# A change to a kernel

A Trainium2 kernel in raw Bass. Each change is traced through the code before it is run; then its result is given, and at the end why.

## The inputs

From the reference program:

~~~python
D_MODEL = 1024
BATCH = 1
SEQ = 256
DEPTH = 1
HEAD_DIM = 64
BLK = 128
A_GROUPS = ((128, 1), (512, 4), (2048, 16))
A_HEADS = 4
B_Q_HEADS = 8
B_KV_HEADS = 2
B_WINDOW = 128
C_HEADS = 4
N_BRANCH = 3
NUM_BUCKETS = 32
MAX_DISTANCE = max(w for w, _ in A_GROUPS)
D_FF = 4 * D_MODEL
CONV_WIDTH = 3
EPS = 1e-6
A_WIDTH = A_HEADS * HEAD_DIM
B_WIDTH = B_Q_HEADS * HEAD_DIM
C_WIDTH = C_HEADS * HEAD_DIM
B_GROUP = B_Q_HEADS // B_KV_HEADS
N_A_GROUP_HEADS = len(A_GROUPS) * A_HEADS
N_BIAS_HEADS = N_A_GROUP_HEADS + B_Q_HEADS
A_QKV_COLS = 3 * N_A_GROUP_HEADS * HEAD_DIM
B_Q_COLS = B_WIDTH
B_KV_COLS = 2 * B_KV_HEADS * HEAD_DIM
C_QKV_COLS = 3 * C_WIDTH
GATE_COLS = N_BRANCH * D_MODEL
OFF_B_Q = A_QKV_COLS
OFF_B_KV = OFF_B_Q + B_Q_COLS
OFF_C = OFF_B_KV + B_KV_COLS
OFF_GATE = OFF_C + C_QKV_COLS
IN_COLS = OFF_GATE + GATE_COLS
SCALE = HEAD_DIM ** -0.5
DEPTH_2 = 2
NA_HEADS = 8
GQA_Q_HEADS = 8
GQA_KV_HEADS = 2
GRID_W = 64
NA_WIN_ROWS = 8
NA_WIN_COLS = 16
def setup_inputs(seed=0):
    out = dict(first_inputs(seed))
    for name, value in second_inputs(seed + 1).items():
        if name != "x":
            out[name + "_2"] = value
    return out
def setup_inputs(seed=0):
    import zlib
    import numpy as np
    out = dict(_drawn_inputs(seed))
    spreads = {}
    factors = {'sinks': 4.972,
     'conv_b': 3.249,
     'norm_mix_2': 8.0,
     'gate_bias_2': 8.0,
     'qk_norm_2': 8.0,
     'na_rpb_2': 6.713,
     'swa_sink_2': 8.0,
     'norm_ffn_2': 8.0}
    for name, (base, spread) in spreads.items():
        noise = np.random.default_rng([zlib.crc32(name.encode()), seed]).standard_normal(out[name].shape)
        drawn = base * np.exp(spread * noise) if base else spread * noise
        out[name] = __import__('jax').numpy.asarray(drawn.astype(out[name].dtype))
    for name, factor in factors.items():
        out[name] = (out[name] * factor).astype(out[name].dtype)
    return out
~~~

## The kernel

This version passes the check below. Parts that the changes do not touch are left out, as marked.

~~~python
from contextlib import ExitStack, contextmanager
from itertools import product as product_of, zip_longest
import numpy as np
import concourse.bass as bass
from concourse import mybir
F32 = mybir.dt.float32
F32R = mybir.dt.float32r
BF16 = mybir.dt.bfloat16
U32 = mybir.dt.uint32
ACT = mybir.ActivationFunctionType
ALU = mybir.AluOpType
AX = mybir.AxisListType
# ... lines 13 to 62 left out
PH = 8
# ... lines 64 to 92 left out
def wait_alone(eng, sem, value, passed):
    eng.wait_ge(sem, value)
    eng.sem_inc(passed, 1)
class Chain:
    def __init__(self, eng, sem):
        self.eng, self.sem, self.base, self.n = eng, sem, 0, 0
# ... lines 99 to 103 left out
    def link(self, ins):
        self.step(ins)
        self.sync()
# ... lines 107 to 113 left out
        before = self.base + self.n
# ... lines 115 to 119 left out
def view(ap, *dims):
    return bass.AP(tensor=ap.tensor, offset=ap.offset, ap=[list(ap.ap[0])] + [list(d) for d in dims])
def build(nc, x_in, wstream, consts, bands, par1, par2, na_bias, experts, out):
    ctx = ExitStack()
    with ctx:
        def sb(name, shape, dt=F32):
            return ctx.enter_context(nc.sbuf_tensor(name, shape, dt))
        def sem(name):
            return ctx.enter_context(nc.semaphore(name))
# ... lines 129 to 136 left out
        SMALL = sb("small", [P, 512])
# ... lines 138 to 152 left out
        before = CONST[:, C_BM:C_BM + S]
# ... lines 154 to 200 left out
        negm, sums, rsum = ([SMALL[:, at + 8 * turn:at + 8 * turn + 8] for turn in range(2)] for at in (224, 240, 256))
# ... lines 202 to 211 left out
        tsq, tshare, tstd, trstd, eps_col = SMALL[:, 320:323], SMALL[:, 324:325], SMALL[:, 326:328], SMALL[:, 328:330], SMALL[:, 330:331]
        fsq, fshare, fstd, frstd = SMALL[:, 332:336], SMALL[:, 336:338], SMALL[:, 338:340], SMALL[:, 340:342]
        HB = D // 2
        def bank(b, n=1):
            return ps[:, b * 512:(b + n) * 512]
        def two(t, b):
            return t[:, 2 * b:2 * b + 2, :].rearrange("p c n -> p (c n)")
        x0_loaded, x1_loaded, ident_loaded, const_loaded, par1_loaded, bias_loaded = sem("x0_loaded"), sem("x1_loaded"), sem("ident_loaded"), sem("const_loaded"), sem("par1_loaded"), sem("bias_loaded")
        w_landed = [sem(f"w_landed{i}") for i in range(SLOTS)]
        held_landed = [sem(f"held_landed{i}") for i in PQ_HELD]
        half_done, squares1 = sem("half_done"), sem("squares1")
        w_hi, w_lo = sem("w_hi"), sem("w_lo")
        gates_on = sem("gates_on")
        heads_hi, heads_lo, mt_hi, mt_lo = sem("heads_hi"), sem("heads_lo"), sem("mt_hi"), sem("mt_lo")
        ff_prod, ff_hi = sem("ff_prod"), sem("ff_hi")
        proj_taken = sem("proj_taken")
        lproj_taken = sem("layer_proj_taken")
        merged = sem("merged")
        wo_taken = sem("wo_taken")
        br_taken = sem("branch_taken")
        zeroed = sem("zeroed")
# ... lines 233 to 241 stand in the diff
        out_stored = sem("out_stored")
        gains1_loaded, gains2_loaded, par2_loaded, na_loaded = sem("gains1_loaded"), sem("gains2_loaded"), sem("par2_loaded"), sem("na_loaded")
        qk_normed, turned_parts = sem("qk_normed"), sem("turned_parts")
        qksq_ready, qkvar_ready, qkstd_ready, qk_ready = sem("qksq_ready"), sem("qkvar_ready"), sem("qkstd_ready"), sem("qk_ready")
        sq_early, var_early = sem("squares_early"), sem("variance_early")
        sc_done, sc_ready = sem("sc_done"), sem("sc_ready")
        topd_ready, texp_ready, routed, gates_ready = sem("topd_ready"), sem("texp_ready"), sem("routed"), sem("gates_ready")
        g_landed = [sem(f"g_landed{i}") for i in range(RING)]
        slot_used = [sem(f"slot_used{i}") for i in range(RING)]
        dots_ready, gelu_ready, w_ready, diag_ready = sem("dots_ready"), sem("gelu_ready"), sem("w_ready"), sem("diag_ready")
        acc_ready = sem("acc_ready")
        first_query, first_scored, first_taken = sem("first_query"), sem("first_scored"), sem("first_taken")
        first_rows = sem("first_rows")
        x_left = sem("x_left_half")
        tile_squared, tile_share, tile_root, tile_rstd, tile_diag = sem("tile_squared"), sem("tile_left_share"), sem("tile_root"), sem("tile_rstd"), sem("tile_diag")
        tile_turned, turned_hi, turned_lo = sem("tile_turned"), sem("tile_turned_hi"), sem("tile_turned_lo")
        pool_passed, dve_passed = sem("pool_waits_passed"), sem("dve_waits_passed")
        class Norm:
            def __init__(self, name):
                self.sq = sem(name + "_squares")
                self.var = sem(name + "_var")
                self.std = sem(name + "_std")
                self.rstd = sem(name + "_rstd")
                self.hn = sem(name + "_normed")
                self.xp = sem(name + "_transposed")
                self.hi = sem(name + "_hi")
                self.hT = sem(name + "_hT")
# ... lines 269 to 293 left out
        def norm_dve_rstd(dve, nm, l, split=None):
# ... lines 295 to 304 left out
            nc.vector.reciprocal(rstd, std).then_inc(nm.rstd, 1)
# ... lines 306 to 354 left out
        def norm_dve_post(dve, ch, nm, gained, split=None):
# ... lines 356 to 383 left out
        def tile_scaled(dve, l, t):
            dve.wait_ge(tile_root, l * TT + t + 1)
            nc.vector.reciprocal(trstd[:, t:t + 1], tstd[:, t:t + 1]).then_inc(tile_rstd, 1)
# ... lines 387 to 410 left out
        def split_hi(act, n, at=0):
# ... lines 412 to 421 left out
        def split_lo(dve, n, at=0):
# ... lines 423 to 425 left out
        def split_pe(pe, n, at=0):
# ... lines 427 to 429 left out
        class At:
            def __init__(self, i, halves, held_turns=0):
                self.layer, self.halves, self.landed = i, i * halves, i * (16 * (halves // SLOTS - held_turns))
# ... lines 433 to 440 left out
        def group_fm(pe, g, b, at=0, parts=(range(KC),), also=None, done=0):
# ... lines 442 to 452 left out
        def half_fm(pe, n, b, h, at=0):
# ... lines 454 to 457 left out
        def half_tok(pe, n, b, h, at=0, also=None):
            if h == 0:
                nc.tensor.matmul(bank(b), ZERO[:, 0:P], ZERO[:, :], start=True, stop=False)
            w = split_pe(pe, n, at)
            for t in range(TT):
                for c in range(h * HC, (h + 1) * HC):
                    if also and t == 0:
                        also(c)
                    ins = product(ps[:, b * 512 + t * GC:b * 512 + (t + 1) * GC], feat(c, t * P, P), cols(w, c % HC * GC, GC),
                                  False, c == KC - 1 and t == TT - 1)
            ins.then_inc(half_done, 1)
        def group_tok(pe, g, b, at=0, also=None):
            for h in range(2):
                half_tok(pe, 2 * g + h, b, h, at, also)
        def pair_tok(pe, n, b, at, also=None):
            for i in range(4):
                w = split_pe(pe, n + i, at)
                if also:
                    also(i)
                for t in range(TT):
                    for c in (2 * i, 2 * i + 1):
# ... lines 479 to 486 stand in the diff
                self.lows = 0
                for b in batches:
                    b.turns = turns_of(b)
                    self.lows += len(b.turns) - 1
                    b.low = self.lows
        class Batch:
            def __init__(self, at, fill, rows, width, q, col, kind, bias=None, sink=None):
                self.at, self.fill, self.rows, self.width, self.q, self.col = at, fill, rows, width, q, col
                self.kind, self.bias, self.sink = kind, bias, sink
                self.n = len(rows)
                self.wide = width + (sink is not None)
                self.blocks = self.n * width // P
                self.copies = -(-self.blocks // 4)
                self.fills = self.copies + 1
                self.values = fill + self.copies
                self.turn = at % 2
                self.direct = False
                self.L = LG[self.turn][:, 0:self.n * self.wide].rearrange("p (n w) -> p n w", n=self.n)
                self.ps = ps[:, 0:self.n * width].rearrange("p (n w) -> p n w", n=self.n)
        def turns_of(b):
            places = []
            for r, (pieces, _) in enumerate(b.rows):
                at = r * b.width
# ... lines 510 to 513 left out
            for side in product_of((0, HD), repeat=4):
# ... lines 515 to 517 left out
                plans.append((sum(max(len(low), len(high)) for low, high in halves), len(halves), halves))
            best = min(plans, key=lambda plan: plan[:2])
            return [[x for pair in zip_longest(low, high) for x in pair if x] for low, high in best[2]]
        def scores_pe(pe, A, b, l=0):
            if b.at:
                pe.wait_ge(A.logits, l * A.batches + b.at)
            for turn, places in enumerate(b.turns):
                if turn:
                    ins.then_inc(A.low, 1)
                    pe.wait_ge(A.low, l * A.lows + b.low)
                for _, at, q, k in places:
                    ins = nc.tensor.matmul(ps[:, at:at + k.shape[-1]], q, k, start=True, stop=True)
            ins.then_inc(A.scores, 1)
        def transposes_pe(pe, A, fill, sources, l, fills=None):
            for f in fills or range(-(-len(sources) // 4)):
                n = fill + f
                if n >= 2:
                    pe.wait_ge(A.pTt, l * A.fills + n - 1)
                for j, src in enumerate(sources[4 * f:4 * f + 4]):
                    ins = nc.tensor.transpose(ps[:, (4 + n % 2) * 512 + j * P:(4 + n % 2) * 512 + (j + 1) * P], src, ident)
                ins.then_inc(A.pTr, 1)
        def transposed_dve(dve, A, fill, count, dst, l, fills=None):
            for f in fills or range(-(-count // 4)):
                n, m = fill + f, min(4, count - 4 * f)
                dve.wait_ge(A.pTr, l * A.fills + n + 1)
                nc.vector.tensor_copy(dst[:, 4 * f * P:(4 * f + m) * P], ps[:, (4 + n % 2) * 512:(4 + n % 2) * 512 + m * P]).then_inc(A.pTt, 1)
        def probs_pe(pe, A, b, fills, l=0):
            per = b.width // P
            far = (min(4 * fills[-1] + 4, b.blocks) - 1) // per >= b.n // 2
            pe.wait_ge(A.probs, 2 * (l * A.batches + b.at) + (2 if far else 1))
            transposes_pe(pe, A, b.fill, [b.L[:, r, k * P:(k + 1) * P] for r in range(b.n) for k in range(per)], l, fills)
        def values_pe(pe, A, b, l=0):
            per = b.width // P
            out = bank(4 + b.values % 2)
            for j in range(b.n // 2):
                pe.wait_ge(A.pTt, l * A.fills + b.fill + max(b.copies - 1, -(-(2 * j + 2) * per // 4)))
                for k in range(per):
                    for side in range(2):
                        r = 2 * j + side
                        ins = nc.tensor.matmul(out[side * HD:(side + 1) * HD, j * P:(j + 1) * P], b.rows[r][1][k], PT[:, r * per + k, :],
                                               start=k == 0, stop=k == per - 1)
            ins.then_inc(A.pTr, 1)
        def logits_dve(dve, ch, A, b, l=0):
            if b.sink is not None:
                ch.step(nc.vector.tensor_copy(b.L[:, :, b.width:], b.sink.unsqueeze(2)))
            dve.wait_ge(A.scores, l * A.batches + b.at + 1)
            src, dst, bias = b.ps, b.L[:, :, 0:b.width], b.bias
            if len(bias.shape) == 3 and bias.shape[1] != b.n:
                src = ps[:, 0:b.n * b.width].rearrange("p (n w) -> p n w", n=bias.shape[1])
                dst = LG[b.turn][:, 0:b.n * b.width].rearrange("p (n w) -> p n w", n=bias.shape[1])
            ch.link(nc.vector.scalar_tensor_tensor(out=dst, in0=src, scalar=SCALE, in1=bias,
                                                   op0=ALU.mult, op1=ALU.add))
            nc.vector.tensor_reduce(negm[b.turn][:, 0:b.n], b.L, AX.X, ALU.max, negate=True).then_inc(A.logits, 1)
        def probs_act(act, A, b, half, l=0):
            if half == 0:
                act.wait_ge(A.logits, l * A.batches + b.at + 1)
# ... lines 574 to 588 stand in the diff
            return slice(b.col // P, b.col // P + b.n // 2), slice(b.q * P, (b.q + 1) * P)
        def heads_out(b):
            return bank(4 + b.values % 2)[:, 0:b.n * HD].rearrange("p (c n) -> p c n", n=P)
        def heads_act(act, A, b, l=0):
            act.wait_ge(A.pTr, l * A.fills + b.values + 1)
            nc.scalar.activation(FH[:, *heads_of(b)], heads_out(b), ACT.Copy).then_inc(heads_hi, 1)
        def heads_dve(dve, ch, A, b, l=0):
            if b.direct:
                dve.wait_ge(heads_hi, A.hi_before + l * (A.early + 2) + A.early + b.direct)
                nc.vector.tensor_tensor(FL[:, *heads_of(b)], heads_out(b), FH[:, *heads_of(b)], ALU.subtract).then_inc(A.pTt, 1)
            else:
                dve.wait_ge(A.pTr, l * A.fills + b.values + 1)
                nc.vector.tensor_copy(OT[:, *heads_of(b)], heads_out(b)).then_inc(A.pTt, 1)
        beta, keeps = LG, HN
        def stick_act(act, A, b):
            act.wait_ge(A.scores, b.at + 1)
            n = b.n * b.width
            nc.scalar.activation(beta[b.turn][:, 0:n], ps[:, 0:n], ACT.Sigmoid, scale=SCALE)
            nc.scalar.activation(keeps[:, b.turn, 0:n], ps[:, 0:n], ACT.Sigmoid, scale=-SCALE).then_inc(A.logits, 1)
        def stick_dve(dve, ch, A, b):
            n, w = b.n * b.width, b.width
            prod = Y.rearrange("p t d -> p (t d)")[:, 8:8 + b.n * (w + 1)].rearrange("p (n w) -> p n w", n=b.n)
            zeros = Y.rearrange("p t d -> p (t d)")[:, 1100:1100 + w]
            ch.step(nc.vector.memset(prod[:, :, w:], 1.0))
            ch.step(nc.vector.memset(zeros, 0.0))
            dve.wait_ge(A.logits, b.at + 1)
            k3 = keeps[:, b.turn, 0:n].rearrange("p (n w) -> p n w", n=b.n)
            mask = not_before[:, S - w:S]
            ch.link(nc.vector.tensor_tensor(k3, k3, view(mask, [0, b.n], [1, w]), ALU.max))
            for r in range(b.n):
                ch.step(nc.vector.tensor_tensor_scan(prod[:, r, 0:w][:, ::-1], k3[:, r, ::-1], zeros, 1.0,
                                                     ALU.mult, ALU.add))
            ch.sync()
# ... lines 622 to 627 stand in the diff
        def heads_parts(eng, A, b, l=0):
            for f in range(A.early):
                if eng is nc.scalar:
                    eng.wait_ge(A.pTt, l * A.fills + b.fill)
                    nc.scalar.activation(two(FH, f), two(OT, f), ACT.Copy).then_inc(heads_hi, 1)
                else:
                    eng.wait_ge(heads_hi, A.hi_before + l * (A.early + 2) + f + 1)
                    nc.vector.tensor_tensor(two(FL, f), two(OT, f), two(FH, f), ALU.subtract).then_inc(heads_lo, 1)
        def early_branch_pe(pe, A, b, g0, chunks, l=0, at=0):
            pe.wait_ge(heads_lo, A.lo_before + l * A.early + -(-len(chunks) // 2))
            for h in range(2):
                first_branch(pe, 2 * g0 + h, 0, h, chunks, at)
        def first_branch(pe, n, b, h, chunks, at):
            w = split_pe(pe, n, at)
            for c in chunks:
                product(ps[:, b * 512 + h * S:b * 512 + (h + 1) * S], cols(w, c * P, P), feat(c, 0, S), c == chunks[0], c == chunks[-1])
        def branches_pe(pe, A, fill, g0, parts, l=0, at=0):
            pe.wait_ge(heads_lo, A.lo_before + (l + 1) * A.early)
            pe.wait_ge(A.pTt, l * A.fills + fill)
            for g in range(BR):
                if g >= 2:
                    pe.wait_ge(br_taken, g - 1 if isinstance(at, int) else l * BR + BR + g - 1)
                group_fm(pe, g0 + g, 3 * (g % 2), at, parts=parts, done=(2, 1, 0, 0)[g])
        def merge_act(act, A, fill, g0, l=0, at=0):
# ... lines 652 to 660 left out
        def merge_dve(dve, ch, A, fill, g0, n_br, gates, l=0, at=0):
            dve.wait_ge(*gates)
            done = 0 if isinstance(at, int) else l * BR + BR
            def merge(g):
# ... lines 665 to 677 left out
                for j in range(1, n_br):
                    ins = nc.vector.tensor_tensor(dst, dst, tmp[:, (j - 1) * 512:j * 512], ALU.add)
                    if j < n_br - 1:
                        ch.link(ins)
# ... lines 682 to 716 left out
        batches1 = []
        def add1(**kw):
            batches1.append(Batch(len(batches1), sum(b.fills for b in batches1), **kw))
        def half(tile3, c, h, sl):
            return tile3[HD * h:HD * (h + 1), c, sl]
        def rows_a(heads, q):
            rows = []
            for h in heads:
                hs = [(g * A_H + h) for g in range(A_G)]
                rows.append(([(half(aqT, j // 2, j % 2, slice(q * P, (q + 1) * P)),
                               half(akT, j // 2, j % 2, slice(0, (q + 1) * P))) for j in hs],
                             [av[:, k, j * HD:(j + 1) * HD] for j in hs for k in range(q + 1)]))
            return rows
        a_blocks = biasA.rearrange("p h g w -> p (h g) w")
        add1(rows=rows_a(range(4), 0), width=3 * P, q=0, col=0, kind="softmax", bias=a_blocks[:, :, P:S])
        for h in (0, 2):
            add1(rows=rows_a((h, h + 1), 1), width=3 * S, q=1, col=h * HD, kind="softmax",
                 bias=a_blocks[:, 3 * h:3 * h + 6, :])
        for q in range(TT):
            rows = [([(half(bqT, h % 4, h // 4, slice(q * P, (q + 1) * P)),
                       bkT[HD * (h // 4):HD * (h // 4 + 1), 0:(q + 1) * P])],
                     [bv[:, k, HD * (h // 4):HD * (h // 4 + 1)] for k in range(q + 1)]) for h in range(B_H)]
            add1(rows=rows, width=(q + 1) * P, q=q, col=A_H * HD, kind="softmax",
                 bias=biasB[:, :, (1 - q) * P:S], sink=PAR[:, P_SK:P_SK + B_H])
        for q in range(TT):
            rows = [([(half(cqT, h // 2, h % 2, slice(q * P, (q + 1) * P)),
                       half(ckT, h // 2, h % 2, slice(0, (q + 1) * P)))],
                     [cv[:, k, h * HD:(h + 1) * HD] for k in range(q + 1)]) for h in range(C_H)]
# ... lines 745 to 751 stand in the diff
            order = []
            for b in batches[1:]:
                past = batches[b.at - 1]
                order += [("N", past, 0), ("S", b)] + ([("V", batches[b.at - 2])] if b.at > 1 else []) + [("N", past, 1)] + turned(past)
            return order + [("N", batches[-1], 0)]
        def last_steps(batches):
            b, last = batches[-2:]
            c = last.copies
            middle = [("T", last, range(1, c - 1))] if c > 2 else []
            return [("N", last, 1), ("O", b), ("V", b), ("T", last, range(1)), ("P", b)] + middle + [("F", b), ("T", last, range(c - 1, c)), ("V", last)]
        order1 = ["G"] * 10 + [("S", batches1[0]), "G", "G"] + attention(batches1)
        order1 += ["G"] * (IN_QKV + IN_GATE - order1.count("G")) + last_steps(batches1)
        assert order1.count("G") == IN_QKV + IN_GATE
        QK_FILLS = (4, 3)
        qk_fill = (0, QK_FILLS[0])
        batches2 = []
        for kind in range(2):
            for q in range(TT):
                rows = []
                for h in range(NQ):
                    if kind == 0:
                        c, k, part = h // 2, 4 + h // 2, h % 2
                        vals = [va[:, t, h * HD:(h + 1) * HD] for t in range(TT)]
                    else:
                        c, k, part = 8 + h % 4, 12, h // 4
                        vals = [vb[:, t, HD * part:HD * (part + 1)] for t in range(TT)]
                    rows.append(([(half(qkT, c, part, slice(q * P, (q + 1) * P)), half(qkT, k, part, slice(0, S)))], vals))
                if kind == 0:
                    bias, sink = naB[:, :, (2 - 2 * q) * GRID_W:(2 - 2 * q) * GRID_W + S], None
                else:
                    bias = view(CONST[:, C_SW + q * S:C_SW + q * S + S], [0, NQ], [1, S])
                    sink = PAR[:, Q_SK:Q_SK + NQ]
                batches2.append(Batch(len(batches2), sum(QK_FILLS) + sum(b.fills for b in batches2), rows=rows, width=S, q=q,
                                      col=kind * NQ * HD, kind="softmax", bias=bias, sink=sink))
# ... lines 786 to 792 stand in the diff
        behind = rest2.index("G") + 1
        order2 += rest2[:behind] + [("Q", 1, range(0, 2)), ("Q", 1, range(2, 3))] + rest2[behind:] + last_steps(batches2)
        assert order2.count("G") == L_PROJ + L_GATE
        N2 = L_PROJ + L_GATE + L_PQ
        block = ctx.enter_context(nc.Block())
        @block.sync
        def _(sp):
            sp.dma_start(X[:, 0, :], x_in[0:P, :]).then_inc(x0_loaded, 16)
            sp.dma_start(CONST[:, C_ID:C_BM], consts[:, C_ID:C_BM]).then_inc(ident_loaded, 16)
            for n in range(SLOTS):
                sp.dma_start(W[:, n, :], wstream[n]).then_inc(w_landed[n], 16)
            def reload(n):
                last = n - SLOTS
                while held(last) is not None:
                    last -= SLOTS
                sp.wait_ge(w_lo, last + 1)
                sp.dma_start(W[:, n % SLOTS, :], wstream[n]).then_inc(w_landed[n % SLOTS], 16)
            whole = (L_HALF - SLOTS) // SLOTS
            with sp.Fori(0, whole) as k:
                for s in range(SLOTS):
                    sp.wait_ge(w_lo, k * SLOTS + s + 1)
                    sp.dma_start(W[:, s, :], wstream[k * SLOTS + SLOTS + s]).then_inc(w_landed[s], 16)
            for n in range(SLOTS + whole * SLOTS, HALVES):
                l, local = divmod(n - L_HALF, L_HALVES)
                if held(n) is not None:
                    continue
                if n >= L_HALF + L_HALVES and 0 < local < SLOTS:
                    sp.wait_ge(g_landed[RING - 1], l * USES * 16)
                reload(n)
                e = local - HELD_BESIDE
                if 0 <= e < len(PQ_HELD):
                    if e == 0:
                        sp.wait_ge(lpT_taken, l * L_FILLS + batches2[-1].values + 1)
                    gains_end = Q_QKN + (e - HELD_ARENA + 1) * HW - Q_GF
                    if gains_end > 0 and e >= HELD_ARENA:
                        sp.wait_ge(n_peer.hn, 4 * l + -(-min(gains_end, D) // GC))
                    sp.dma_start(held_place(e), wstream[L_HALF + l * L_HALVES + 2 * LG_PQ + PQ_HELD[e]]).then_inc(held_landed[e], 16)
            sp.wait_ge(x_ready, 3 * LAYERS + 2 * TT - 1)
            sp.wait_ge(g_landed[RING - 1], LAYERS * USES * 16)
            sp.dma_start(out[0:P, :], X[:, 0, :]).then_inc(out_stored, 16)
            sp.wait_ge(x_left, (LAYERS + 1) * TT)
            sp.dma_start(out[P:S, 0:HB], X[:, 1, 0:HB]).then_inc(out_stored, 16)
            sp.wait_ge(out_stored, 48)
        @block.gpsimd
        def _(pool):
# ... lines 838 to 843 stand in the diff
                q4 = QK[:, :, 2 * NQ * HD:].rearrange("p t (h s d) -> p t h s d", s=2, d=32)
                x1, x2 = q4[:, :, :, 0, :], q4[:, :, :, 1, :]
                cos = view(CONST[:, C_COS:C_COS + 1], [32, TT], [0, 10], [1, 32])
                sin = view(CONST[:, C_SIN:C_SIN + 1], [32, TT], [0, 10], [1, 32])
                r4 = [rots[j // 2][:, j % 2, :].rearrange("p (t h d) -> p t h d", t=TT, h=10) for j in range(4)]
                for j, (a, c) in enumerate(((x1, cos), (x2, sin), (x1, sin), (x2, cos))):
                    nc.gpsimd.tensor_tensor(r4[j], a, c, ALU.mult).then_inc(turned_parts, 1)
# ... lines 851 to 856 stand in the diff
                        wait_alone(pool, first_rows, rows, pool_passed)
                    nc.gpsimd.indirect_dma_start(
                        ring[:, r, :], None, experts,
                        bass.IndirectOffsetOnAxis(ap=EIDX[:, b, c * RING + r:c * RING + r + 1], axis=0)).then_inc(g_landed[r], 16)
                def gathers(k, b):
                    wait_alone(pool, routed, l * ROUTES + k + 1, pool_passed)
                    for c in range(PASSES):
                        for r in range(RING):
                            gather(b, c, r, l * USES + k * PASSES + c)
                for r in range(RING):
                    gather(0, 0, r, l * USES, l * 2 + r + 1 if r < 2 else None)
                wait_alone(pool, routed, l * ROUTES + 1, pool_passed)
                for r in range(RING):
                    gather(0, 1, r, l * USES + 1)
                gathers(1, 1)
                with pool.Fori(0, STEPS // 2 - 1) as i:
                    for b in range(2):
                        gathers(i * 2 + (2 + b), b)
        @block.tensor
        def _(pe):
            for r in range(RING):
# ... lines 878 to 883 left out
            for what in order1:
# ... lines 885 to 904 left out
                elif what[0] == "S":
                    b = what[1]
                    pe.wait_ge(proj_taken, 9 if b.at < 3 else 12 if b.at < 5 else 15)
                    scores_pe(pe, AT1, b)
                elif what[0] == "T":
                    probs_pe(pe, AT1, what[1], what[2])
                elif what[0] == "P":
                    pe.wait_ge(proj_taken, IN_QKV + IN_GATE)
                    early_branch_pe(pe, AT1, what[1], G_BR, PARTS1[0])
                elif what[0] == "F":
                    first_branch(pe, 2 * G_BR + 2, 3, 0, PARTS1[0], 0)
                elif what[0] == "V":
                    values_pe(pe, AT1, what[1])
            branches_pe(pe, AT1, fill_o1, G_BR, PARTS1)
# ... lines 919 to 955 left out
            for l in range(LAYERS):
# ... lines 957 to 981 left out
                for what in order2:
# ... lines 983 to 990 left out
                    elif what[0] == "Q":
# ... lines 992 to 994 left out
                        transposes_pe(pe, AT2, qk_fill[part], [QK[:, t, c * P:(c + 1) * P] for c in range(h0 // 2, h1 // 2) for t in range(TT)],
                                      l, what[2])
                    elif what[0] == "S":
                        part = what[1].at // TT
                        pe.wait_ge(lpT_taken, l * L_FILLS + qk_fill[part] + QK_FILLS[part])
                        scores_pe(pe, AT2, what[1], l)
                    elif what[0] == "T":
                        pe.wait_ge(lproj_taken, l * N2 + L_PROJ)
                        probs_pe(pe, AT2, what[1], what[2], l)
                    elif what[0] == "P":
                        pe.wait_ge(lproj_taken, l * N2 + L_PROJ + L_GATE)
                        early_branch_pe(pe, AT2, what[1], G_LAYER + LG_BR, PARTS2[0], l, at)
                    elif what[0] == "F":
                        first_branch(pe, 2 * (G_LAYER + LG_BR) + 2, 3, 0, PARTS2[0], at)
                    elif what[0] == "V":
                        values_pe(pe, AT2, what[1], l)
                branches_pe(pe, AT2, fill_o2, G_LAYER + LG_BR, PARTS2, l, at)
# ... lines 1012 to 1108 left out
        def _(act):
# ... lines 1110 to 1157 left out
            for what in order1:
                if what == "G":
                    split_hi(act, 2 * g + SLOTS)
                    if due:
                        probs_act(act, AT1, *due.pop(0))
# ... lines 1163 to 1166 left out
                elif what[0] == "S" and what[1].kind == "softmax":
                    due += [(what[1], 0), (what[1], 1)]
                elif what[0] == "S":
                    for b, half in due:
                        probs_act(act, AT1, b, half)
                    due = []
                    stick_act(act, AT1, what[1])
                elif what[0] == "O":
                    heads_parts(nc.scalar, AT1, what[1])
                elif what[0] == "F":
                    gates_act(3 * KC, (proj_taken, IN_QKV + IN_GATE))
                elif what[0] == "V" and what[1].direct:
                    heads_act(act, AT1, what[1])
            merge_act(act, AT1, fill_o1, G_BR)
# ... lines 1181 to 1239 left out
            for l in range(LAYERS):
# ... lines 1241 to 1286 left out
                for what in order2:
                    if what == "G":
                        split_hi(act, L_HALF + 2 * g + SLOTS, at)
                        if due:
                            probs_act(act, AT2, *due.pop(0), l)
# ... lines 1292 to 1302 left out
                    elif what[0] == "O":
                        heads_parts(nc.scalar, AT2, what[1], l)
                    elif what[0] == "F":
                        gates_act(2 * KC, (lproj_taken, l * N2 + L_PROJ + L_GATE))
                    elif what[0] == "V" and what[1].direct:
                        heads_act(act, AT2, what[1], l)
                merge_act(act, AT2, fill_o2, G_LAYER + LG_BR, l, at)
# ... lines 1310 to 1415 left out
        def _(dve):
# ... lines 1417 to 1425 left out
            for what in order1:
# ... lines 1427 to 1430 left out
                if what == "G":
# ... lines 1432 to 1434 left out
                    if stick:
                        stick_dve(dve, ch, AT1, stick)
                        stick = None
                elif what[0] == "T":
                    probs_dve(dve, ch, AT1, what[1], what[2])
                elif what[0] == "V":
                    heads_dve(dve, ch, AT1, what[1])
                elif what[0] == "O":
                    heads_parts(nc.vector, AT1, what[1])
                elif what[0] == "N":
                    normed_dve(dve, ch, AT1, what[1], what[2])
                elif what[0] in "PF":
                    pass
                elif what[1].kind == "softmax":
                    if what[1].at == 0:
                        dve.wait_ge(bias_loaded, BANDS_PARTS * 16)
                    logits_dve(dve, ch, AT1, what[1])
# ... lines 1452 to 1454 left out
            merge_dve(dve, ch, AT1, fill_o1, G_BR, 3, (gates_on, 1))
            dve.wait_ge(par1_loaded, 16)
            for g in range(WO):
# ... lines 1458 to 1462 left out
                ch.step(nc.vector.tensor_tensor(YG[:, :, g * GC:(g + 1) * GC], Y[:, :, g * GC:(g + 1) * GC],
                                                view(PAR[:, P_POST + g * GC:P_POST + (g + 1) * GC], [0, TT], [1, GC]), ALU.mult))
# ... lines 1465 to 1527 left out
            for t in range(TT):
# ... lines 1529 to 1535 left out
                nc.vector.reciprocal(frstd[:, t:t + 1], fstd[:, t:t + 1]).then_inc(ff_rstd, 1)
# ... lines 1537 to 1549 left out
            for l in range(LAYERS):
# ... lines 1551 to 1571 left out
                def heads_var(part):
                    dve.wait_ge(qksq_ready, l * 2 + part + 1)
                    ch.link(nc.vector.tensor_reduce(hssq[part], qksq[part].rearrange("p t (h d) -> p (t h) d", d=HD), AX.X, ALU.add))
                    nc.vector.tensor_scalar(hssq[part], hssq[part], 1.0 / HD, EPS, ALU.mult, ALU.add).then_inc(qkvar_ready, 1)
                def heads_normed(part):
# ... lines 1577 to 1579 left out
                    ch.link(nc.vector.reciprocal(hrstd[part], hrstd[part]))
                    qk = QK[:, :, h0 * HD:h1 * HD]
                    qk4 = qk.rearrange("p t (h d) -> p t h d", d=HD)
                    ch.link(nc.vector.tensor_tensor(qk4, qk4, view(hrstd[part], [n, TT], [1, n], [0, HD]), ALU.mult))
                    return nc.vector.tensor_tensor(qk, qk, view(PAR[:, Q_QKN + h0 * HD:Q_QKN + h1 * HD], [0, TT], [1, n * HD]), ALU.mult)
                g, later = 0, []
                for what in order2:
# ... lines 1587 to 1603 left out
                    elif what[0] == "S":
                        if what[1].at == 0:
                            dve.wait_ge(na_loaded, (l + 1) * len(NA_AFTER) * 16)
                        logits_dve(dve, ch, AT2, what[1], l)
                    elif what[0] == "Q":
                        h0, h1 = QK_PARTS[what[1]]
                        transposed_dve(dve, AT2, qk_fill[what[1]], h1 - h0, qkT[:, h0 // 2:h1 // 2, :].rearrange("p c n -> p (c n)"), l, what[2])
                    elif what[0] == "T":
                        probs_dve(dve, ch, AT2, what[1], what[2], l)
                    elif what[0] == "O":
                        heads_parts(nc.vector, AT2, what[1], l)
                    elif what[0] == "N":
                        normed_dve(dve, ch, AT2, what[1], what[2], l)
                    elif what[0] == "V":
                        heads_dve(dve, ch, AT2, what[1], l)
                merge_dve(dve, ch, AT2, fill_o2, G_LAYER + LG_BR, 2, (gates_on, l + 2), l, at)
# ... lines 1620 to 1623 left out
                for g in range(WO):
# ... lines 1625 to 1639 left out
                    nc.vector.tensor_tensor(HN[:, :, g * GC:(g + 1) * GC], dst,
                                            view(PAR[:, Q_GF + g * GC:Q_GF + (g + 1) * GC], [0, TT], [1, GC]), ALU.mult).then_inc(n_peer.hn, 1)
# ... lines 1642 to 1644 left out
                def keyed(rc, k):
                    if isinstance(k, int):
                        at = PH + k % 3 if k < PH else k - PH
                        scores = SC[:, at:at + 1, :, :]
                    else:
                        scores = SC[:, bass.ds(k - PH, 1), :, :]
                    def ranked(j):
                        vals, best, where = scores[:, 0, j, :] if isinstance(k, int) else keys[:, j, :], sv[:, j, :], si[:, j, :]
                        def first():
                            if j == 0 and not isinstance(k, int):
                                rc.link(nc.vector.tensor_copy(keys, scores.rearrange("p a s n -> p (a s) n")))
                            rc.link(nc.vector.max(best[:, 0:8], vals))
                            rc.link(nc.vector.max_index(where[:, 0:8], best[:, 0:8], vals))
                        def second():
                            rc.link(nc.vector.match_replace(vals, best[:, 0:8], vals, LOWEST))
                            rc.link(nc.vector.max(best[:, 8:16], vals))
# ... lines 1661 to 1663 left out
                def paired(rc, k, b, t, gates_free=None):
                    def sums():
                        rc.sync()
                        rc.step(nc.vector.tensor_copy(siF, si))
                        rc.link(nc.vector.tensor_tensor(cand.rearrange("p (a b) -> p a b", a=TOPK), view(sv[:, 0, :], [1, TOPK], [0, TOPK]),
                                                        view(sv[:, 1, :], [0, TOPK], [1, TOPK]), ALU.add))
                        rc.link(nc.vector.max(topv[:, 0:8], cand))
                    def first():
                        rc.link(nc.vector.max_index(sel[:, 0, 0:8], topv[:, 0:8], cand))
                        rc.link(nc.vector.match_replace(cand, topv[:, 0:8], cand, LOWEST))
                    def second():
                        rc.link(nc.vector.max(topv[:, 8:16], cand))
                        rc.step(nc.vector.max_index(sel[:, 0, 8:16], topv[:, 8:16], cand))
                    both = tuple((j, eq, eq.rearrange("p (k a) -> p k a", a=TOPK)) for j, eq in enumerate((eqA, eqB)))
                    def split():
# ... lines 1679 to 1681 left out
                        rc.link(nc.vector.tensor_scalar(sel[:, 2, :], sel[:, 0, :], TOPK - 1, None, ALU.bitwise_and))
                        rc.link(nc.vector.tensor_copy(abF, sel[:, 1:3, :]))
                    def matched():
                        for j, eq, eq3 in both:
                            rc.step(nc.vector.tensor_tensor(eq3, view(abF[:, j, :], [1, TOPK], [0, TOPK]), view(iota16, [0, TOPK], [1, TOPK]), ALU.is_equal))
                    def taken():
                        rc.sync()
                        for j, eq, eq3 in both:
                            rc.step(nc.vector.tensor_tensor(eq3, eq3, view(siF[:, j, :], [0, TOPK], [1, TOPK]), ALU.mult))
                    def rows():
# ... lines 1692 to 1695 left out
                        rc.link(nc.vector.scalar_tensor_tensor(out=eF[:, 0, :], in0=eF[:, 0, :], scalar=float(NKEY), in1=eF[:, 1, :],
                                                               op0=ALU.mult, op1=ALU.add))
                        nc.vector.tensor_scalar(EIDX[:, b, :], eF[:, 0, :], lbase, None, ALU.add).then_inc(routed, 1)
                    def gates():
# ... lines 1700 to 1702 left out
                        rc.link(nc.vector.reciprocal(ersum, esum))
                        nc.vector.tensor_scalar(GWT[:, b, :], topv, ersum, None, ALU.mult).then_inc(gates_ready, 1)
                    return sums, first, second, split, matched, taken, rows, gates
# ... lines 1706 to 1711 left out
                def first_key(j):
                    vals = bank(4 + j)[:, 0:NKEY]
                    rc.link(nc.vector.max(sv[:, j, 0:HALF], vals))
                    rc.link(nc.vector.max_index(si[:, j, 0:HALF], sv[:, j, 0:HALF], vals))
                def second_key(j):
# ... lines 1717 to 1719 left out
                    rc.link(nc.vector.max(sv[:, j, HALF:TOPK], rest))
                    rc.step(nc.vector.max_index(si[:, j, HALF:TOPK], sv[:, j, HALF:TOPK], rest))
                def halves_as_rows(at):
                    return (lambda: rc.step(nc.vector.tensor_copy(siF[:, 0, at:at + HALF], si[:, 0, at:at + HALF])),
                            lambda: rc.link(nc.vector.tensor_scalar(siF[:, 1, at:at + HALF], si[:, 1, at:at + HALF], float(l * EXPERTS), None, ALU.add)))
                def pick_rows(at, keys_n, shift, out0, free=None):
                    n, wide = HALF, HALF * keys_n
                    rc.step(nc.vector.tensor_scalar(sel[:, 1, 0:n], sel[:, 0, at:at + n], shift, None, ALU.logical_shift_right))
                    rc.link(nc.vector.tensor_scalar(sel[:, 2, 0:n], sel[:, 0, at:at + n], keys_n - 1, None, ALU.bitwise_and))
                    rc.link(nc.vector.tensor_copy(abF[:, :, 0:n], sel[:, 1:3, 0:n]))
                    eqs = [(j, eq[:, 0:wide].rearrange("p (k a) -> p k a", a=keys_n)) for j, eq in enumerate((eqA, eqB))]
                    for j, eq3 in eqs:
                        rc.step(nc.vector.tensor_tensor(eq3, view(abF[:, j, :], [1, n], [0, keys_n]), view(iota16, [0, n], [1, keys_n]), ALU.is_equal))
                    rc.sync()
                    for j, eq3 in eqs:
                        rc.step(nc.vector.tensor_tensor(eq3, eq3, view(siF[:, j, :], [0, n], [1, keys_n]), ALU.mult))
# ... lines 1736 to 1752 left out
                rc.link(nc.vector.tensor_tensor(cand[:, 0:HALF * HALF].rearrange("p (a b) -> p a b", a=HALF), view(sv[:, 0, :], [1, HALF], [0, HALF]),
                                                view(sv[:, 1, :], [0, HALF], [1, HALF]), ALU.add))
                rc.link(nc.vector.max(topv[:, 0:HALF], cand[:, 0:HALF * HALF]))
                rc.link(nc.vector.max_index(sel[:, 0, 0:HALF], topv[:, 0:HALF], cand[:, 0:HALF * HALF]))
# ... lines 1757 to 1764 left out
                nc.vector.reciprocal(rstd, std).then_inc(n_peer.rstd, 1)
# ... lines 1766 to 1769 left out
                rc.link(nc.vector.tensor_tensor(cand.rearrange("p (a b) -> p a b", a=TOPK), view(sv[:, 0, :], [1, TOPK], [0, TOPK]),
                                                view(sv[:, 1, :], [0, TOPK], [1, TOPK]), ALU.add))
                rc.link(nc.vector.match_replace(cand, topv[:, 0:HALF], cand, LOWEST))
                lo_query(5)
                rc.link(nc.vector.max(topv[:, HALF:TOPK], cand))
                rc.link(nc.vector.max_index(sel[:, 0, HALF:TOPK], topv[:, HALF:TOPK], cand))
# ... lines 1776 to 1783 left out
                rc.link(nc.vector.reciprocal(ersum, esum))
# ... lines 1785 to 1942 left out
def kernel(**inputs):
# ... lines 1944 to 1948 left out
    for name, a in laid.items():
        arrays["in_" + name] = np.ascontiguousarray(a, dtype=np.float32)
        args.append(nc.dram_tensor("in_" + name, a.shape, F32, kind="ExternalInput").ap())
    result = nc.dram_tensor("result", (S, D), F32, kind="ExternalOutput").ap()
    build(nc, *args, result)
    return run(nc, [arrays], core_ids=[0]).results[0]["result"].reshape(1, S, D)
~~~

## The check

Each version is built for the chip and then run in the instruction-level simulator with its race detector on. The run must end, and the outputs must be finite and agree with the reference within bounds. A version can fail by a data race, a semaphore race, a deadlock, NaN or inf, wrong values, a read of memory that it has not written, or a refusal by the build. The simulator fills memory that was never written with NaN and refuses most reads of bytes that still belong to an earlier tile.

## Change 1, to the kernel above

~~~diff
--- before.py
+++ after.py
@@ -233,9 +233,10 @@
         dve_step, route_step = sem("dve_step"), sem("route_step")
         x_ready = sem("x_ready")
         low_scores, llow_scores = sem("low_scores"), sem("layer_low_scores")
+        inverse_ready = sem("inverse_ready")
         scores_ready, logits_ready, exps_ready, probs_ready = sem("scores_ready"), sem("logits_ready"), sem("exps_ready"), sem("probs_ready")
         pT_ready, pT_taken = sem("pT_ready"), sem("pT_taken")
-        lscores_ready, llogits_ready, lexps_ready, lprobs_ready = sem("layer_scores_ready"), sem("layer_logits_ready"), sem("layer_exps_ready"), sem("layer_probs_ready")
+        lscores_ready, llogits_ready, lprobs_ready = sem("layer_scores_ready"), sem("layer_logits_ready"), sem("layer_probs_ready")
         lpT_ready, lpT_taken = sem("layer_pT_ready"), sem("layer_pT_taken")
         ff_tile, ff_squared, ff_share, ff_root, ff_rstd = sem("ff_tile"), sem("ff_squared"), sem("ff_left_share"), sem("ff_root"), sem("ff_rstd")
         ff_init, ff_conv, ff_gelu, ff_gated = sem("ff_init"), sem("ff_conv"), sem("ff_gelu"), sem("ff_gated")
@@ -479,8 +480,8 @@
                         ins = product(bank(b + t), feat(c, t * P, P), cols(w, c % 2 * 2 * GC, 2 * GC), c == 0, c == KC - 1)
                 ins.then_inc(half_done, 1)
         class Attn:
-            def __init__(self, low, scores, logits, exps, probs, pTr, pTt, batches, fills, early, hi_before, lo_before):
-                self.low, self.scores, self.logits, self.exps, self.probs = low, scores, logits, exps, probs
+            def __init__(self, low, scores, logits, soft_before, probs, pTr, pTt, batches, fills, early, hi_before, lo_before):
+                self.low, self.scores, self.logits, self.soft_before, self.probs = low, scores, logits, soft_before, probs
                 self.early, self.hi_before, self.lo_before = early, hi_before, lo_before
                 self.pTr, self.pTt = pTr, pTt
                 self.batches, self.fills = len(batches), fills
@@ -574,15 +575,21 @@
             for r in range(half * b.n // 2, (half + 1) * b.n // 2):
                 ins = nc.scalar.activation(b.L[:, r, :], b.L[:, r, :], ACT.Exp, bias=negm[b.turn][:, r:r + 1],
                                            accum_out=sums[b.turn][:, r:r + 1])
-            ins.then_inc(A.exps, 1)
+            ins.then_inc(exps_ready, 1)
         def normed_dve(dve, ch, A, b, half, l=0):
             if b.kind != "softmax":
                 return
             r0, r1 = half * b.n // 2, (half + 1) * b.n // 2
-            dve.wait_ge(A.exps, 2 * (l * A.batches + b.at) + half + 1)
-            ch.link(nc.vector.reciprocal(rsum[b.turn][:, r0:r1], sums[b.turn][:, r0:r1]))
-            part = b.L[:, r0:r1, 0:b.width]
-            nc.vector.tensor_tensor(part, part, view(rsum[b.turn][:, r0:r1], [1, r1 - r0], [0, b.width]), ALU.mult).then_inc(A.probs, 1)
+            dve.wait_ge(exps_ready, A.soft_before + 2 * (l * A.batches + b.at) + half + 1)
+            nc.vector.reciprocal(rsum[b.turn][:, r0:r1], sums[b.turn][:, r0:r1]).then_inc(inverse_ready, 1)
+        def normed_pool(pool, A, b, l=0):
+            if b.kind != "softmax":
+                return
+            for half in range(2):
+                r0, r1 = half * b.n // 2, (half + 1) * b.n // 2
+                part = b.L[:, r0:r1, 0:b.width]
+                wait_alone(pool, inverse_ready, A.soft_before + 2 * (l * A.batches + b.at) + half + 1, pool_passed)
+                nc.gpsimd.tensor_tensor(part, part, view(rsum[b.turn][:, r0:r1], [1, r1 - r0], [0, b.width]), ALU.mult).then_inc(A.probs, 1)
         def probs_dve(dve, ch, A, b, fills, l=0):
             transposed_dve(dve, A, b.fill, b.blocks, PT.rearrange("p k n -> p (k n)"), l, fills)
         def heads_of(b):
@@ -622,6 +629,7 @@
             b3 = beta[b.turn][:, 0:n].rearrange("p (n w) -> p n w", n=b.n)
             ch.link(nc.vector.tensor_tensor(b3, b3, prod[:, :, 1:], ALU.mult))
             mask = before[:, S - w:S]
+            dve.wait_ge(A.probs, 2 * b.at)
             nc.vector.tensor_tensor(b3, b3, view(mask, [0, b.n], [1, w]), ALU.mult).then_inc(A.probs, 2)
         def straight(batches):
             batches[-2].direct, batches[-1].direct = 1, 2
@@ -745,7 +753,7 @@
             add1(rows=rows, width=(q + 1) * P, q=q, col=(A_H + B_H) * HD, kind="stick")
         fill_o1 = sum(b.fills for b in batches1)
         straight(batches1)
-        AT1 = Attn(low_scores, scores_ready, logits_ready, exps_ready, probs_ready, pT_ready, pT_taken, batches1, 0, 3, 0, 0)
+        AT1 = Attn(low_scores, scores_ready, logits_ready, 0, probs_ready, pT_ready, pT_taken, batches1, 0, 3, 0, 0)
         def turned(b):
             return ["G", ("T", b, range(0, min(2, b.copies)))] + (["G", ("T", b, range(2, b.copies))] if b.copies > 2 else ["G"])
         def attention(batches):
@@ -786,7 +794,8 @@
         fill_o2 = sum(QK_FILLS) + sum(b.fills for b in batches2)
         straight(batches2)
         L_FILLS = fill_o2
-        AT2 = Attn(llow_scores, lscores_ready, llogits_ready, lexps_ready, lprobs_ready, lpT_ready, lpT_taken, batches2, L_FILLS, 2, 5, 3)
+        SOFT1 = 2 * sum(b.kind == "softmax" for b in batches1)
+        AT2 = Attn(llow_scores, lscores_ready, llogits_ready, SOFT1, lprobs_ready, lpT_ready, lpT_taken, batches2, L_FILLS, 2, 5, 3)
         order2 = ["G"] * (L_PROJ - 2) + [("Q", 0, range(0, 2)), "G", ("Q", 0, range(2, 4)), "G",
                                          ("S", batches2[0]), "G", "G"]
         rest2 = attention(batches2)
@@ -838,6 +847,8 @@
             nc.gpsimd.memset(ZERO[:, :], 0.0)
             nc.gpsimd.memset(eps_col, EPS)
             nc.gpsimd.memset(lbase, 0.0).then_inc(zeroed, 1)
+            for b in batches1:
+                normed_pool(pool, AT1, b)
             pool.wait_ge(const_loaded, 16)
             for l in range(LAYERS):
                 wait_alone(pool, qk_normed, l + 1, pool_passed)
@@ -851,6 +862,8 @@
                 wait_alone(pool, turned_parts, l * 4 + 4, pool_passed)
                 nc.gpsimd.tensor_tensor(x1, r4[0], r4[1], ALU.subtract).then_inc(qk_ready, 1)
                 nc.gpsimd.tensor_tensor(x2, r4[2], r4[3], ALU.add).then_inc(qk_ready, 1)
+                for b in batches2:
+                    normed_pool(pool, AT2, b, l)
                 def gather(b, c, r, use, rows=None):
                     wait_alone(pool, slot_used[r], use + 1, pool_passed)
                     if rows:
~~~

### Trace

1. Hunks in the diff's order.
- Semaphores: `inverse_ready` is added and `lexps_ready` dropped, so the number of semaphores is unchanged.
- `Attn`: field `exps` becomes the integer `soft_before`.
- `probs_act` now increments `exps_ready` for both attentions.
- `normed_dve` keeps only the reciprocal into `rsum`, which increments `inverse_ready` and has lost its `ch.link`.
- `normed_pool` is new: it multiplies `b.L[:, r0:r1, 0:b.width]` by `rsum` on GpSimd and increments `A.probs`.
- `stick_dve` gains `dve.wait_ge(A.probs, 2 * b.at)`.
- `AT1` gets 0; `AT2` gets `SOFT1`.
- The Pool stream gains a loop over `batches1` after the memsets, and one over `batches2` after the rotation in each layer.

2. Counts of `exps_ready`. `batches1` holds one A batch at q=0, two at q=1, two B batches (at 0 to 4, softmax) and two stick batches (at 5, 6). `SOFT1` is therefore 10. ACT increments once per half, only in `probs_act`, and `stick_act` does not touch this semaphore. The first DVE wait is 0+0+0+1 = 1; batch 4 half 1 waits 8+1+1 = 10. Layer 0 batch 0 half 0 waits 11, batch 3 half 1 waits 10+6+2 = 18. Layer 1 batch 0 waits 10+8+1 = 19. The four `batches2` are all softmax, so there are 8 increments per layer. The values match, and one engine alone increments.

3. Counts of `inverse_ready`. DVE issues N(b,0) and then N(b,1) for each b: `attention` puts `("N", past, 0)` before S and `("N", past, 1)` after it, and the last batch's half 1 heads `last_steps`. Pool waits the same numbers in the same order, half 0 then half 1. Stick batches return early on both sides. Pool's wait k therefore names exactly DVE's k-th reciprocal.

4. `probs_ready` now has two incrementing engines. Can PE's wait be met by the wrong one? Pool brings it from 0 to 10 over batches 0 to 4. DVE's stick batch 5 waits 2*5 = 10 before its incrementing multiply, taking it to 12; batch 6 waits 12, its own earlier increment, and takes it to 14. PE waits 1 or 2 for batch 0, 9 or 10 for batch 4, and 11 or 12 for batch 5. Without the new wait a DVE +2 could have stood in for Pool's; `dve.wait_ge(A.probs, 2 * b.at)` orders them. In AT2 only Pool increments `lprobs_ready`. Can Pool's half 1 complete ahead of half 0? The Trainium skill's GPSIMD reference describes each core starting N+1 only when its share of N is done, and an instruction as complete when all eight are, so the increments keep their order.

5. Does that new wait hang DVE? For b=5 the order is N(4,0), S(5), V(3), N(4,1), then "G", where `if stick:` runs `stick_dve`. Line 1452 to 1454, where `stick` is set, is left out, but S(5) is the step that carries it and the run is under "G". Both reciprocals of batch 4 are thus issued before DVE waits for 10. ACT pops both halves of batch 4 from `due` under the two "G" steps between S(4) and S(5), before `stick_act`, so the exps of batch 4 arrive. Pool then needs nothing else. There is no cycle.

6. Data order for `b.L`. ACT writes exp into row halves, then `exps_ready`, DVE reciprocal, `inverse_ready`, Pool: Pool reads after ACT transitively. While Pool multiplies half 0, ACT may write half 1: disjoint rows. For batch 0, n=4 and halves are rows 0-1 and 2-3; for batch 1, n=2, rows 0 and 1. PE's `probs_pe` waits by `far`: batch 1 has per=6 and 12 blocks, so fills range(0,2) reach block 7, row 1, giving far and the wait for both halves. Batch 0 has per=3; block 7 is row 2 and also far. Batch 3 has n=8, per=1: fills 0 and 1 reach block 7, far. The single-fill `range(1)` of the last batch (n=8, per=2) reaches row 1, not far, and PE reads only rows 0 and 1 there.

7. Overwrite of `b.L` and `rsum` at batch b+2. The risky sequence is DVE writing `LG[turn]` or `rsum[turn]` while Pool still reads for b. DVE's T(b) steps come in the iteration for b+1, with `dve.wait_ge(A.pTr, ...)`; PE raised that after waiting for both Pool halves of b, because the last fill is always far. S(b+2), including the sink's `tensor_copy`, and N(b+2,0) follow on DVE. So Pool(b) → PE → DVE → overwrite, and ACT's rewrite of `sums[turn]` hangs off `A.logits` of b+2 by the same path. Crossing from batch 6 or from AT1 to AT2 and between layers passes through the same transposes.

8. The removed `ch.link`. Its sync protected the multiply's read of `rsum`, which now sits on Pool behind `inverse_ready`. Did any neighbour lean on that sync? After N comes S, whose `logits_dve` has its own `ch.link` between the logits and the reduce; V reads PSUM after `pTr`; T likewise; `stick_dve` links its own steps. DVE code under "G" is partly left out, and no printed line leans on the removed link. The chain counts itself in `step`, so no constant moves.

9. Pool's queue position. The memsets and `zeroed` stay first. AT1 norms need only DVE. Next come `const_loaded` and `qk_normed`, which belong to the layer after. In a layer, rotation stands before the norms: can batch 0's norm be held by `qk_normed` while DVE is held by batch 0? `order2` places N(0,0), S(1), N(0,1), G, then both Q 1 steps, then T(0). The first DVE or PE step needing Pool's norm is T(0), already behind Q 1, which uses the rotated heads. The place of `heads_normed` on DVE is left out, but it must precede DVE's Q 1 in the passing order, so Pool passes the rotation before T(0) is needed. The rotation's own waits on `turned_parts` are Pool's.

10. Gathers follow the norms. Their indices come from `routed` and `first_rows`, products of the stage after this attention, and nothing printed in attention waits on `g_landed` of its own layer. The previous layer's gathers must be consumed to finish that layer's x, so Pool reaches `qk_normed` in time.

11. Legality. Operands are fp32 in SBUF; PSUM is not touched, as the skill's PSUM page demands of GpSimd. The broadcast `[1, r1-r0], [0, b.width]` keeps dim 0 as partitions. Each core reads its own partitions, and `rsum` is DVE's, covered by a semaphore; consecutive Pool instructions share no data across cores. `wait_alone` adds 10 plus 8 per layer to `pool_passed`, on which no printed line waits.

12. Weighing: the riskiest new access is Pool's in-place multiply on `b.L` against DVE's rewrite two batches later, closed by `dve.wait_ge(A.pTr, ...)` behind PE's `pe.wait_ge(A.probs, ...)`. The shared `probs_ready` is closed by the wait in `stick_dve`. No fault was found; a pass is forecast, with the remaining doubt in the left-out DVE "G" lines.

Verdict before the run: it passes the check (chance of passing: 88 in 100).

### Result

The version passed the check. It also gave the right result on a Trainium2 chip.

## Why change 1 passed

A near version failed with a semaphore race:

~~~text
SemaphoreRace: DVE (I-12509) increments semaphore 144:probs_ready from 10 to 12 and is not ordered after PE (I-2493)'s wait for it >= 9, which can be met by Pool (I-387) (incremented it to 9) and also by this update: on hardware the wait may pass after either.
~~~

From that version to this one:

~~~diff
--- before.py
+++ after.py
@@ -630,4 +630,5 @@
             ch.link(nc.vector.tensor_tensor(b3, b3, prod[:, :, 1:], ALU.mult))
             mask = before[:, S - w:S]
+            dve.wait_ge(A.probs, 2 * b.at)
             nc.vector.tensor_tensor(b3, b3, view(mask, [0, b.n], [1, w]), ALU.mult).then_inc(A.probs, 2)
         def straight(batches):
~~~

Most exposed is `probs_ready`. Before the change DVE made every increment on it, in its own order. Now Pool raises it for softmax batches 0 to 4 (0 to 10), while DVE still adds 2 for each stick batch.

PE's `probs_pe` for batch 4 (n=8, per=2) waits for 8+1 = 9 on its first fills: block 7 is row 3, not `far`. DVE signals `inverse_ready` and goes on, so nothing else holds its stick multiply until Pool has normalised batch 4. Its +2 could then carry the count past 9 and let PE transpose rows that Pool has not yet scaled.

The near version's message names this: DVE's update from 10 to 12 against PE's wait for `>= 9`, which Pool's increment to 9 can also meet. The only differing line is `dve.wait_ge(A.probs, 2 * b.at)`: 10 for batch 5, 12 for batch 6. DVE can add only after Pool's ten increments, when a wait for 9 or 10 is already met.

The rule, that an increment which a `>=` wait did not count, and which could meet that wait in place of one it counted, must be ordered after that wait or after the increments it counted, agrees with the message. This version also gave the right result on a chip; the near version on a chip is not run.

The trace in hindsight. One detail of step 4 is false, without weight for the verdict: by `far`, PE waits only for 2 at batch 0 (block 7 is row 2 of 4) and only for 12 at batch 5 (block 3 is row 3 of 4), never for 1 or 11. Step 4 decided it: it names two incrementing engines and the added wait that keeps DVE's +2 from standing in for Pool's. Its values, 10 then 12 for DVE and 9 or 10 for PE at batch 4, recount correctly, and the message shows the same 9, 10 and 12. Step 7 passes over `stick_act` rewriting `beta` (`LG`) after `A.scores`; PE's T(3) precedes S(5) and T(4) precedes S(6), so PE's order covers it. Steps 5, 8 and 9 leaned on left-out DVE lines: where `stick` is set, the code under "G", and where `heads_normed` runs. The result shows no hang or race there.

To carry over. When part of the work that raises one counting semaphore moves to another engine, list every engine that still increments it, and check that each increment which a consumer's `>=` wait does not count, and which could meet that wait in place of one it counts, is ordered after the increments that it counts, or after that wait itself.
